# A change to a kernel

A Trainium2 kernel in raw Bass. Each change is traced through the code before it is run; then its result is given, and at the end why.

## The inputs

From the reference program:

~~~python
D_MODEL = 1024
BATCH = 1
SEQ = 1024
DEPTH = 2
GRID_W = 64
CTX_LEN = 256
EPS = 1e-6
NEG = -1e30
Q_BLOCK = 128
ROPE_DIM = 64
ROPE_THETA = 10000.0
A_HEADS = 8
A_KV_HEADS = 2
A_HEAD_DIM = ROPE_DIM
A_WINDOW = 128
B_HEADS = 4
B_HEAD_DIM = ROPE_DIM
C_HEADS = 4
C_Q_RANK = 256
C_KV_RANK = 128
C_NOPE_DIM = 128
C_ROPE_DIM = ROPE_DIM
C_V_DIM = 128
D_HEADS = 8
D_HEAD_DIM = 64
D_WIN_ROWS = 8
D_WIN_COLS = 16
MIX_EVEN = A_HEADS * A_HEAD_DIM + B_HEADS * 2 * B_HEAD_DIM
MIX_ODD = C_HEADS * C_V_DIM + D_HEADS * D_HEAD_DIM
EVEN_SPLITS = (A_HEADS * A_HEAD_DIM, A_KV_HEADS * A_HEAD_DIM, A_KV_HEADS * A_HEAD_DIM, B_HEADS * 2 * B_HEAD_DIM, B_HEADS * 2 * B_HEAD_DIM, B_HEADS * 2 * B_HEAD_DIM, MIX_EVEN)
ODD_SPLITS = (C_Q_RANK, C_KV_RANK, C_ROPE_DIM, D_HEADS * D_HEAD_DIM, D_HEADS * D_HEAD_DIM, D_HEADS * D_HEAD_DIM, MIX_ODD)
IN_EVEN = sum(EVEN_SPLITS)
IN_ODD = sum(ODD_SPLITS)
DEPTH_2 = 1
PLE_DIM = 256
HEAD_DIM = 64
ATTN_WIDTH = D_MODEL // 2
SSM_GROUP = 16
def setup_inputs(seed=0):
    out = dict(first_inputs(seed))
    for name, value in second_inputs(seed + 1).items():
        if name != "x":
            out[name + "_2"] = value
    return out
def setup_inputs(seed=0):
    import zlib
    import numpy as np
    out = dict(_drawn_inputs(seed))
    spreads = {}
    factors = {'ev_norm_g': 8.0,
     'ev_b_ada': 3.395,
     'ev_a_sink': 8.0,
     'ev_b_lambda': 8.0,
     'ev_b_subln_g': 8.0,
     'od_norm_g': 8.0,
     'od_b_ada': 4.978,
     'od_c_q_norm_g': 8.0,
     'od_c_kv_norm_g': 8.0,
     'od_d_rpb': 8.0,
     'final_norm_g': 3.056,
     'mix_norm_2': 8.0,
     'q_norm_2': 8.0,
     'k_norm_2': 8.0,
     'lambda_re_2': 64.0,
     'lambda_im_2': 55.016,
     'log_dt_2': 57.976,
     'b_re_2': 64.0,
     'b_im_2': 64.0,
     'c_re_2': 64.0,
     'c_im_2': 64.0,
     'b_glu_2': 40.836,
     'ple_norm_2': 64.0,
     'p_2': 2.893,
     'w_ple_gate_2': 4.329,
     'w_ple_proj_2': 2.895}
    for name, (base, spread) in spreads.items():
        noise = np.random.default_rng([zlib.crc32(name.encode()), seed]).standard_normal(out[name].shape)
        drawn = base * np.exp(spread * noise) if base else spread * noise
        out[name] = jnp.asarray(drawn.astype(out[name].dtype))
    for name, factor in factors.items():
        out[name] = (out[name] * factor).astype(out[name].dtype)
    return out
~~~

## The kernel

This version passes the check below. Parts that the changes do not touch are left out, as marked.

~~~python
import math
from contextlib import ExitStack
import numpy as np
import concourse.bass as bass
from concourse import mybir
F32 = mybir.dt.float32
ACT = mybir.ActivationFunctionType
ALU = mybir.AluOpType
AX_X = mybir.AxisListType.X
P = 128
D = 1024
KC = D // P
S = 1024
L = 256
NT = S // P
NTC = (S + L) // P
# ... lines 17 to 87 left out
def build(nc, io, out):
    x, ctx_in = io["x"][0], io["ctx"][0]
    ctx = ExitStack()
    with ctx:
# ... lines 92 to 118 left out
        RP = sb("RP", 7168)
# ... lines 120 to 149 left out
        s_weight_sums = sem("weight_combinations_ready")
# ... lines 151 to 270 left out
        def kview(ap):
            return ap.rearrange("(k p) c -> p k c", p=P)
# ... lines 273 to 278 left out
        def plan_ada(w_ada, layer, part, with_ctx):
            return {"kind": "ada", "w_ada": w_ada, "layer": layer, "part": part, "w": [], "steps": [],
                    "chunks": 4 if part == "cols" else 2,
                    "conditions": 2 if with_ctx and part == "rows" else 1}
        def plan_ada_chunk(a):
            j = len(a["w"]) + (0 if a["part"] == "cols" else 4)
            step = {"n": None, "fill": None, "turned": []}
            if len(a["w"]) < a["chunks"]:
                first = a["layer"] == 0 and a["part"] == "cols"
                n = new_weights(kview(a["w_ada"][:, j * 512:(j + 1) * 512]), KC, 512, slot=2 + j if first else None)
# ... lines 289 to 389 left out
        def new_quad(slab, rows):
            q = {"slab": slab, "rows": rows}
            for name in ("p1", "p2", "p6", "p7", "p5", "p4", "p3"):
                q[name] = main.new("act" if name == "p1" else "dve")
            if slab["n"] is not None:
                weights[slab["n"]]["last"] = q["p3"]
# ... lines 396 to 421 left out
        def plan_seven(kind, src, tiles, dst, plain, pieces, sums_at, first_at, y=None, gain=None, back=False, turned_by=None, ahead=(),
                       ahead_sums=None, in_classes=False):
            n = new_weights(src, KC, 512)
            turns = 0 if kind == "copy" else 4
            side = "dve" if kind == "rope" else "act"
            r = {"kind": kind, "w": n, "dst": dst, "turns": turns, "lhs": "h", "gain": gain, "y": y, "tiles": [], "back": back,
                 "plain": [], "seven": [], "slab": new_slab(n, pieces), "first_at": first_at, "ahead": ahead,
                 "in_classes": in_classes}
            def tile(t):
                return {"t": t, "m": None, "hook": None, "jobs": [], "needs": None}
            def number_turn(j):
                if turns:
                    j["f"] = turn.new(turned_by or ("act" if j["t"] % 2 else "dve"))
                    j["st"] = new_stage(j["f"])
            if kind == "gate":
                first = len(y_free)
                y_free.extend([None] * len(tiles))
            for t in tiles[:plain]:
                j = tile(t)
                j["m"] = main.new(side)
                number_turn(j)
                r["plain"].append(j)
                r["tiles"].append(j)
            for t in tiles[plain::2]:
                a, b = tile(t), tile(t + 1)
                at = 2048 * (row_pairs[0] % 2)
                home = sums_at[:, at:at + 2048]
                if ahead and t == tiles[-2]:
                    for u in ahead:
                        number_scores_ahead(u)
                    home = home if ahead_sums is None else ahead_sums
                view = home.rearrange("p (i k t) -> p i k t", i=4, k=4)
                q = new_quad(r["slab"], new_rows(hT3, t, t + 1, [view[:, i] for i in range(4)]))
                q["a"], q["b"] = a, b
                for j in (b, a) if kind == "qknorm" else ():
                    j["rq"] = new_rms()
                number_turn(b)
                number_turn(a)
                r["seven"].append(q)
                r["tiles"] += [a, b]
            if kind == "gate":
                y_free[first:] = [(s_stage, j["st"] + 1) for j in r["tiles"]]
            return r
# ... lines 465 to 641 left out
        def plan_out_pairs(w_out, tiles, yT, src, dst, kind, gain, modulated, schedule, pieces, sums_at):
            ws = [new_weights(kview(w_out[:, 512 * j:512 * j + 512]), KC, 512) for j in range(2)]
# ... lines 644 to 685 left out
        stages = []
        with_ctx, tokens = list(range(NTC)), list(range(NT))
# ... lines 688 to 697 left out
        stages += [even_cols, plan_norm(with_ctx, 0, True)]
# ... lines 699 to 720 left out
        first_proj = plan_first(kview(we[:, 0:512]), with_ctx, qaT)
# ... lines 722 to 735 left out
        for t in with_ctx:
            for hp in range(4):
                pieces, tiles = banded_pieces(t, lambda t, lo, hi: mask_window[:, (lo - t + 1) * P:(hi - t + 1) * P])
                pairs.append({"t": t, "hp": hp, "first": hp == 0, "last": hp == 3, "pieces": pieces, "key_tiles": tiles,
                              "qk": [[(qaT[64 * a:64 * a + 64, hp, t * P:(t + 1) * P], kaT[64 * a:64 * a + 64, hp // 2, :])
                                      for a in range(2)]],
                              "v": va, "vc": [64 * (hp // 2)] * 2, "y": 128 * hp, "to": y_window[:, :, t * P:(t + 1) * P]})
        stages.append(plan_proj(kview(we[:, 512:768]), KC, 256, "kv_window", [8, 9] + tokens, (kaT, va), turns=2,
                                ahead=pairs[0], ahead_at=8))
        stages.append(plan_pairs("window", pairs, HD ** -0.5, [even_rows]))
        qbT, kbT, vb = q_view(0, 4, 1280), q_view(5120, 4, 1280), q_view(10240, 10, 512)
        homes = [[RX[:, 1024 * i:1024 * i + 1024] for i in range(3)], [RP[:, 4096 + 1024 * i:5120 + 1024 * i] for i in range(3)]]
        pairs = []
        for t in with_ctx:
            k0 = 0 if t < NT else S
            for h in range(4):
                pairs.append({"t": t, "hp": h, "first": h == 0, "last": h == 3, "pieces": short_first(k0, S + L - k0),
                              "key_tiles": list(range(k0 // P, NTC)),
                              "qk": [[(qbT[b:b + 64, h, t * P:(t + 1) * P], kbT[b:b + 64, h, :]) for b in (0, 64)]],
                              "v": vb, "vc": [128 * h], "y": 128 * h, "to": y_even[t * P:(t + 1) * P, 512:1024]})
        stages += [plan_seven(kind, kview(we[:, 768 + 512 * j:1280 + 512 * j]), with_ctx, dst_j, (2, 0, 0)[j], homes[j % 2],
                              RP[:, 0:4096], RQ[:, 15360:15616], turned_by="act",
                              ahead=pairs[:2] if kind == "copy" else (), ahead_sums=RP[:, 5120:7168])
                   for j, (kind, dst_j) in enumerate((("rope", qbT), ("rope", kbT), ("copy", vb)))]
        att_diff = plan_pairs("diff", pairs, HD ** -0.5, [odd_cols])
        stages.append(att_diff)
        yT = q_view(0, 8, 1280)
        at = lambda home, *cs: [home[:, c:c + 1024] for c in cs]
        columns = [at(RQ, 10240, 11264, 12288, 13312), at(RQ, 14336, 15360) + at(RX, 0, 1024)]
        gate_homes = RP[:, 2048:6144], RP[:, 6144:6400]
        stages.append(plan_across(kview(we[:, 2304:2816]), yT[:, 0:4, :], columns, *gate_homes, y_window, inverse_window, True, False,
                                  att_diff["context"]))
        att_diff["next"] = stages[-1]
        stages.append(plan_seven("gate", kview(we[:, 2816:3328]), with_ctx, yT[:, 4:8, :], 0, at(RQ, 10240, 11264, 12288),
                                 *gate_homes, (y_even, 512), gain="subln"))
        first_group = [((4, 1), 0, 2), ((5, 0), 0, 2), ((5, 1), 0, 2), ((6, 0), 0, 2)]
        def out_sums_at(y):
            def at(p):
                v = hT3[:, :, S:S + L] if p == 1 else y[:, :, 256 * (p - 2):256 * (p - 1)]
                v = v.rearrange("p (k h) (q t) -> p h q k t", h=2, q=2)
                return [v[:, i // 2, i % 2] for i in range(4)]
            return at
        out_pieces = [[RQ[:, 10240 + 1024 * i:11264 + 1024 * i] for i in range(3)], [RQ[:, 13312 + 1024 * i:14336 + 1024 * i] for i in range(3)]]
        out_groups = [((2, 0, 2), 0, 2), ((2, 1, 0), 0, 2), ((2, 1, 1), 0, 2), ((2, 1, 2), 0, 2)]
        stages.append(plan_out_pairs(io["ev_w_out"][0], with_ctx, yT, None, x_mid, "gated", 1, True,
                                     out_groups + [((4, 0, 2), 1, 2), ((4, 1, 0), 1, 2), ((4, 1, 1), 1, 2), ((4, 1, 2), 1, 2)],
                                     out_pieces, out_sums_at(yT)))
        out_even = stages[-1]
        wo = io["od_w_in"][0]
        qnT, vm, kpT = q_view(0, 4, 1024), q_view(9216, 10, 512), RQ[:, 14336:15616]
        queries_turned = RQ[:, 5120:6144].rearrange("p (h k r) -> p h k r", h=4, k=2)
        keys_turned = RQ[:, 6144:6656].rearrange("p (h r) -> p h r", h=4)
        absorbed = RQ[:, 6656:7680].rearrange("p (h k r) -> p h k r", h=4, k=2)
        qpT = RX[:, 0:2048].rearrange("p (a b) -> p a b", a=2)
        cqT = RP[:, 0:2048].rearrange("p (a b) -> p a b", a=2)
        ckvT = q_view(7680, 1, 1280)
        gs = out_even["groups"]
        turns_odd = planned([(i, gs[2], 2 if i == 0 else 1) for i in range(7)])
        stages.append(plan_proj(kview(wo[:, 0:448]), KC, 448, "latent_in", with_ctx, (cqT, ckvT, kpT), turns=4,
                                jobs=turns_odd, needs={0: gs[1], 8: gs[2]}, absorb_at={3: 3, 5: 2}))
        wqb = io["od_c_w_qb"][0]
        wkvb = io["od_c_w_kvb"][0]
        latent_in = stages[-1]
        plain_queries = plan_direct(kview(wqb), 2, [192 * h for h in range(4)], S, qnT, rhs="cq")
        w_kv = new_weights(kview(wkvb), 1, 1024, slot=3)
        weights[w_kv].update(before=None, nth=2)
        pairs = []
        for t in tokens:
            for hp in range(2):
                pairs.append({"t": t, "hp": hp, "first": hp == 0, "last": hp == 1, "pieces": full_pieces(0, S + L),
                              "key_tiles": list(range(NTC)),
                              "qk": [[(qpT[64 * a:64 * a + 64, hp, t * P:(t + 1) * P], kpT[64 * a:64 * a + 64, :])
                                      for a in range(2)],
                                     [(qnT[:, 2 * hp + a, t * P:(t + 1) * P], ckvT[:, 0, :]) for a in range(2)]],
                              "v": vm, "vc": [256 * hp, 256 * hp + 128], "y": 256 * hp, "to": y_odd[t * P:(t + 1) * P, 0:512]})
        stages.append(plain_queries)
        stages.append(plan_proj(None, 2, 768, "rope_part", tokens, qpT, turns=2, lhs="cq", w=plain_queries["w"],
                                beside={"w": w_kv, "lhs": "ckv", "dst": vm},
                                beside_at={2: [0, 1], 3: [2], 4: [3, 4], 5: [5], 6: [6, 7], 7: [8, 9]}, ahead=pairs[0], ahead_at=3))
        att_latent = plan_pairs("latent", pairs, 192 ** -0.5, [odd_rows])
        stages.append(att_latent)
        qdT, kdT, vd = q_view(0, 4, 1024), q_view(4096, 4, 1280), q_view(9216, 10, 512)
        columns = [[RQ[:, 9216 + 1024 * i:10240 + 1024 * i] for i in range(4)],
# ... lines 819 to 825 stand in the diff
        bias_tables = [[RX[:, 0:896], RX[:, 896:1792]], [RX[:, 1792:2688], RS[:, 1024:1920]]]
        def grid_bias(lane, hp):
            def table(t, lo, hi):
                b = bias_tables[hp % 2][lane]
                return b[:, 384:640] if t == 0 else b[:, 640:896] if t == NT - 1 else b[:, 0:384]
            return table
        pairs = []
        for hp in range(4):
            for t in tokens:
                pieces, tiles = banded_pieces(t, lambda t, lo, hi: [grid_bias(a, hp)(t, lo, hi) for a in range(2)])
                pairs.append({"t": t, "hp": hp, "first": t == 0, "last": t == NT - 1, "pieces": pieces, "key_tiles": tiles,
                              "qk": [[(qdT[64 * a:64 * a + 64, hp, t * P:(t + 1) * P], kdT[64 * a:64 * a + 64, hp, :])
                                      for a in range(2)]],
                              "v": vd, "vc": [128 * hp, 128 * hp + 64], "y": 128 * t, "to": y_grid[:, hp, :]})
        att_grid = plan_pairs("grid", pairs, HD ** -0.5)
        stages.append(att_grid)
        yT2 = q_view(0, 8, 1024)
        at = lambda home, *cs: [home[:, c:c + 1024] for c in cs]
        columns = [at(RX, 0, 1024) + at(RQ, 12288, 13312), at(RQ, 14336, 8192, 9216, 11264)]
        stages.append(plan_seven("gate", kview(wo[:, 1984:2496]), tokens, yT2[:, 0:4, :], 2, at(RQ, 8192, 9216, 11264),
                                 *gate_homes, (y_odd, 0), back=True))
        stages.append(plan_across(kview(wo[:, 2496:3008]), yT2[:, 4:8, :], columns, *gate_homes, y_grid, inverse_grid, False, True))
        out_pieces = [[RQ[:, c:c + 1024] for c in cs] for cs in ((8192, 9216, 11264), (12288, 13312, 14336))]
        out_groups = [((2, 1, 0), 0, 2), ((2, 1, 1), 0, 2), ((2, 1, 2), 0, 2), ((3, 0, 2), 0, 2)]
        stages.append(plan_out_pairs(io["od_w_out"][0], tokens, yT2, x_mid, x_out, "final", 2, False, out_groups,
                                     out_pieces, out_sums_at(yT2)))
        out_odd = stages[-1]
        gs = out_odd["groups"]
        gs[1]["side"] = "act"
        turns_mix = planned([(2, gs[1], 4), (3, gs[1], 4)])
        w2 = io["w_in_2"][0]
        qT, kT, vl = q_view(4096, 4, 1024), q_view(8192, 4, 1024), q_view(12288, 8, 512)
        u_ssm = RQ[:, 0:4096].rearrange("p (g s c) -> p g s c", g=32, s=8)
        stages += [prep,
                   plan_proj(kview(w2[:, 1024:1536]), KC, 512, "copy", tokens[:4], vl, side="act",
                             jobs=turns_mix, needs={0: gs[0]}),
                   plan_proj(kview(w2[:, 2048:2560]), KC, 512, "ssm_in", tokens, u_ssm, side="act", lhs="h8",
                             hooks={1: "c", 2: "end", 5: "toeplitz"}, needs={0: gs[1]}),
                   ]
        stages[-2]["tiles"][2]["turned_behind"] = (1, 3, 5, 7)
        stages[-2]["tiles"][3]["turned_behind"] = (0, 2, 4, 6)
        mask_dilated = RM[:, 0:832]
        far_values = [[RX[:, 512 * i:512 * i + 512] for i in range(4)],
                      [RX[:, 2048:2560], RX[:, 2560:3072], RP[:, 3072:3584], RP[:, 3584:4096]]]
        pairs = []
        for t in tokens:
            for hp in range(4):
                far = 32 * (t - 1) if t >= 3 else 0
                key_tiles = [t - 1, t] if far else list(range(t + 1))
                w = far + P * len(key_tiles)
                end = 448 if far else 832
                pieces = [{"at": 0, "k0": P * key_tiles[0], "w": w, "far": far, "add": mask_dilated[:, end - w:end]}]
                pairs.append({"t": t, "hp": hp, "first": hp == 0, "last": hp == 3, "pieces": pieces, "far": far,
                              "key_tiles": key_tiles,
                              "qk": [[(qT[64 * a:64 * a + 64, hp, t * P:(t + 1) * P], kT[64 * a:64 * a + 64, hp, :])
                                      for a in range(2)]],
                              "v": vl, "vc": [128 * hp, 128 * hp + 64], "y": 128 * hp, "to": y_dil[:, :, t * P:(t + 1) * P]})
        stages += [plan_seven(kind, kview(w2[:, c:c + 512]), ts, dst_j, 0, homes[j % 2], RP[:, 0:4096], YR[:, 0:256],
                                   gain=gain, turned_by="act", ahead=pairs[:2] if kind == "copy" else (),
                                   in_classes=dst_j is qT)
                        for j, (kind, c, ts, dst_j, gain) in enumerate((("qknorm", 0, tokens, qT, 0), ("qknorm", 512, tokens, kT, 1),
                                                                        ("copy", 1024, tokens[4:], vl, None)))]
        dilated_queries, dilated_values = stages[-3], stages[-1]
        for q in dilated_queries["seven"][:2]:
            q["rows"]["after"] = (q["rows"]["ready"] - 1) % 2
        att_dil = plan_pairs("dilated", pairs, HD ** -0.5)
        stages.append(att_dil)
        ssm = {"kind": "ssm", "gates": [], "attention": [], "send": [], "quads": []}
        gate_w = [new_weights(kview(w2[:, c:c + 512]), KC, 512) for c in (2560, 1536)]
        def plan_gate():
            n = len(ssm["gates"])
            e = {"n": n, "w": gate_w[0], "m": main.new("act"), "a": None, "t": n}
            ssm["gates"].append(e)
            weights[e["w"]]["last"] = e["m"]
        token_columns = [new_columns(hT3[:, :, 512 * g:512 * g + 512], [RP[:, c:c + 1024] for c in (4096, 5120, 6144)])
                         for g in range(2)]
        gate_rows = []
        for b, home in ((1, gate[:, 0:2048]), (0, RQ[:, 2048:4096])):
            block = [w_buf(gate_w[1])[:, :, 256 * b + P * j:256 * b + P * j + P] for j in range(2)]
            view = home.rearrange("p (i k t) -> p i k t", i=4, k=4)
# ... lines 906 to 951 left out
        for j in range(2):
            n = new_weights(kview(io["w_ple_gate_2"][0][:, 512 * j:512 * j + 512]), KC, 512)
# ... lines 954 to 995 left out
        def weight_sums(slab):
            w = slab["w"]
            pieces = [p if len(p.shape) == 3 else p.rearrange("p (k c) -> p k c", k=4) for p in slab["pieces"]]
# ... lines 999 to 1028 left out
        PROJ = ("rope", "kv_window", "copy", "gate", "latent_in", "rope_part", "qknorm", "ssm_in")
# ... lines 1030 to 1129 left out
        def _(sp):
            row = lambda ap, n: ap.rearrange("(a n) -> a n", a=1).broadcast_to([P, n])
            for n in range(n_weights):
# ... lines 1133 to 1141 left out
                if n == gate_w[1]:
                    main.wait_full(sp, dilated_values["seven"][-1]["p3"])
                    main.wait_drained(sp, dilated_values["seven"][0]["p3"])
# ... lines 1145 to 1171 left out
        def _(gp):
# ... lines 1173 to 1210 left out
            for si, st in enumerate(stages):
# ... lines 1212 to 1231 left out
                elif k == "ssm_prep":
# ... lines 1233 to 1241 left out
                    for i in [q["rows"]["after"] for q in dilated_queries["seven"][:2]]:
# ... lines 1243 to 1346 left out
                elif k == "gate":
                    for j in st["tiles"]:
# ... lines 1349 to 1355 left out
                        if stages[si + 2]["kind"] == "final" and t == 3:
                            load_ssm_parameters()
                elif k in ("gated", "final", "plain"):
# ... lines 1359 to 1377 left out
                    for i, j in enumerate(ts):
                        if st["gated_here"] and i == 0:
                            for n in range(4, 7):
                                load_y_and_gate(ts[n])
                            gp.dma_start(w_proj, kview(io["w_ple_proj_2"][0])).then_inc(s_pw, 16)
# ... lines 1383 to 1390 left out
                elif k == "ssm":
# ... lines 1392 to 1437 left out
                    gp.dma_start(wglu, kview(io["w_glu_2"][0])).then_inc(s_wglu, 16)
# ... lines 1439 to 1462 left out
        def _(pe):
# ... lines 1464 to 1498 left out
            def seven_products(p, spots, behind=lambda: None):
                slab, rows = p["slab"], p["rows"]
                w, a, b = slab["w"], rows["a"], rows["b"]
                t1, t2, t3, t4 = weight_sums(slab)
# ... lines 1503 to 1512 left out
                pe.wait_ge(s_weight_sums, slab["ready"])
# ... lines 1514 to 1718 left out
            for si, st in enumerate(stages):
# ... lines 1720 to 1834 left out
                elif k in PROJ:
# ... lines 1836 to 1838 left out
                    for j in st["plain"] if "seven" in st else st["tiles"]:
# ... lines 1840 to 1882 left out
                    if "seven" in st:
                        to_turn = [None, unturned] if unturned is not None else carried
                        unturned = None
                        for p in st["seven"]:
# ... lines 1887 to 1890 left out
                            if p is st["seven"][-1] and st["ahead"]:
# ... lines 1892 to 1901 left out
                        elif k == "copy":
                            copied.append((main, p["p3"]))
                        if stages[si + 1]["kind"] == "final":
# ... lines 1905 to 1909 left out
                    if unturned is not None and stages[si + 1]["kind"] not in PROJ and k != "kv_window":
# ... lines 1911 to 1916 left out
                    if k in ("copy", "kv_window"):
# ... lines 1918 to 2301 left out
        def vector_ssm(dve, st, step, sig, drained, fence, mark, combined_weights, combined_rows, gate_quad):
# ... lines 2303 to 2309 left out
            for q, (fr, fi) in enumerate(st["send"]):
# ... lines 2311 to 2314 left out
                si = main.bank(fi).rearrange("p (r m) -> p r m", r=4)
# ... lines 2316 to 2318 left out
                tt(ta, ei[:, rs, :], si, M)
                tt(vst[1][:, rs, :], er[:, rs, :], si, M)
# ... lines 2321 to 2341 left out
            for i in range(4):
                combined_weights(st["columns"][0], i)
            combined_rows(st["rows"][0])
            def second_rows(spot):
                if spot == 0:
                    combined_rows(st["rows"][1])
            gate_quad(st["quads"][0], second_rows)
            gate_quad(st["quads"][1], lambda spot: None)
            for i in range(4):
                combined_weights(st["columns"][1], i)
# ... lines 2352 to 2371 left out
        def _(dve):
# ... lines 2373 to 2535 left out
            def combined_rows(rows):
                if rows.get("n") is not None:
                    wait_weights(dve, rows["n"])
                if rows.get("after") is not None:
                    dve.wait_ge(s_kept[3 + rows["after"]], 16)
                s = rows["view"]
                (a11, a12), (a21, a22) = rows["a"], rows["b"]
                step(tt(s[0], a21, a22, ALU.add))
                tt(s[2], a11, a21, ALU.subtract)
                step(tt(s[1], s[0], a11, ALU.subtract))
                sig(tt(s[3], a12, s[1], ALU.subtract), s_row_sums)
            def combined_weights(slab, i):
                w = slab["w"]
                b11, b12, b21, b22 = w[:, 0:4, 0:256], w[:, 0:4, 256:512], w[:, 4:8, 0:256], w[:, 4:8, 256:512]
                t1, t2, t3, t4 = weight_sums(slab)
                if i == 0:
                    if slab["n"] is not None:
                        wait_weights(dve, slab["n"])
                    last = tt(t3, b22, b12, ALU.subtract)
                elif i == 1:
                    last = tt(t2, t3, b11, ALU.add)
                elif i == 2:
                    last = tt(t4, b21, t2, ALU.subtract)
                else:
                    last = tt(t1, b12, b11, ALU.subtract)
                sig(last, s_weight_sums)
                fence()
# ... lines 2563 to 2615 left out
            def out_pairs(st, product):
# ... lines 2617 to 2632 left out
                def rows_combined(pair):
# ... lines 2634 to 2637 left out
                    combined_rows(pair["rows"])
# ... lines 2639 to 2647 left out
                for p, pair in enumerate(pairs):
# ... lines 2649 to 2653 left out
                    for c in range(2):
                        if p == 0:
                            for i, j in enumerate(pair["tiles"]):
# ... lines 2657 to 2663 left out
                                if i == 0:
                                    for n in range(3):
                                        combined_weights(st["slabs"][c], n)
                                    if c == 0 and not plain:
                                        combined_rows(pairs[1]["rows"])
                                else:
                                    combined_weights(st["slabs"][c], 3)
# ... lines 2671 to 2721 left out
            def seven_sums(st, p, nxt, pieces, to_turn, g):
# ... lines 2723 to 2730 left out
                def between(spot):
                    if spot:
                        return
                    if nxt:
                        combined_rows(nxt["rows"])
                    for s, i in pieces:
                        combined_weights(s, i)
                    for x in to_turn:
                        if turn.side[x[1]["f"]] == "dve":
                            turned(*x)
                quarters(p, so_a, so_b, st["first_at"], lambda: free(a), lambda: free(b), between)
                if st["kind"] == "gate":
                    mark(s_tile_sum)
                    gates_seen[0] += 1
                    dve.wait_ge(s_tile_silu, gates_seen[0])
                    gated_y(st, b, g + 1)
                elif st["kind"] == "rope":
                    rotated(so_b, b)
                elif st["kind"] == "qknorm":
                    head_squares(so_b, b)
                last_quarter(p, so_a)
                if st["kind"] == "gate":
                    mark(s_tile_sum)
                    gates_seen[0] += 1
                    dve.wait_ge(s_tile_silu, gates_seen[0])
                    gated_y(st, a, g)
                elif st["kind"] == "rope":
                    rotated(so_a, a)
                elif st["kind"] == "qknorm":
                    head_squares(so_a, a)
                    heads_normed(so_b, b)
                    heads_normed(so_a, a)
            carried = []
            unturned = None
            for si, st in enumerate(stages):
                k = st["kind"]
                if k == "norm":
                    for j in st["tiles"][1:4:2]:
                        first_squares(j)
                    for j in st["tiles"][:4]:
                        norm_tile(j)
                    vectors_turned()
                    for q in range(4):
                        if q:
                            first_modulation(q)
                        first_scales(q)
                        normed_groups(st["jobs"][2 * q:2 * q + 2])
                        if q == 0:
                            lambda_sums()
                        if q == 2:
                            for j in st["tiles"][4:7]:
                                norm_tile(j)
                    mark(s_mod)
                    mods[0] += 1
                    dve.wait_ge(s_mod, mods[0])
                    norm_tile(st["tiles"][7])
                    dve.wait_ge(s_tabs, 16 * 3)
                elif k in ("gated", "final", "plain"):
                    if k == "final":
                        dve.wait_ge(s_mask, 32)
                    def product(j):
                        i = j["at"]
                        dve.wait_ge(s_yg[i % 3], 32 * (i // 3 + 1))
                        sig(tt(y_tile(i), y_tile(i), gate_tile(i), ALU.mult), s_prod)
                    out_pairs(st, product)
                elif k == "crossed":
                    main.wait_full(dve, st["context"][0])
                    for i in range(4):
                        combined_weights(st["columns"][0], i)
                    for n in st["w"]:
                        wait_weights(dve, n)
                    combined_rows(st["rows"][0])
                    for b in (1, 3):
                        f = st["context"][b]
                        main.wait_full(dve, f)
                        drained(main, dve.tensor_copy(st["dst"][1][:, b, S:S + L], main.bank(f)[:, 0:L]), f)
                    for i, q in enumerate(st["quads"]):
                        def between(spot):
                            if spot == 0 and i in (0, 2, 3):
                                combined_rows(st["rows"][i or 1])
# ... lines 2811 to 2818 stand in the diff
                        for i in range(4):
                            combined_weights(st["columns"][0], i)
                        combined_rows(st["rows"][0])
                    def gated_columns_of(b, g, e, so):
                        dve.wait_ge(s_scaled, e["ready"])
                        if st["back"]:
                            cut = lambda v: v.rearrange("p (b r c) -> p b r c", b=4, r=16)
                            o = st["dst"][:, b, :].rearrange("p (r b c) -> p b r c", r=16, b=8)[:, 4 * g:4 * g + 4]
                            sig(tt(o, cut(so), cut(y_stage(e["g"])), ALU.mult), s_gated)
                        else:
                            sig(tt(so, so, y_stage(e["g"]), ALU.mult), s_gated)
                    for i, q in enumerate(st["quads"]):
                        (b, g, for_b), (a, _, for_a) = q["halves"]
                        if st["back"]:
                            so_a, so_b = gate[:, 1024:1536], gate[:, 1536:2048]
                        else:
                            so_a, so_b = [st["dst"][:, v, 512 * g:512 * g + 512] for v in (a, b)]
                        def between(spot):
                            if spot:
                                return
                            if i == 0:
                                combined_rows(st["rows"][1])
                                for x in carried:
                                    if turn.side[x[1]["f"]] == "dve":
                                        turned(*x)
                            if i < 2:
                                for n in (2 * i, 2 * i + 1):
                                    combined_weights(st["columns"][1], n)
                            elif nxt:
                                if i == 3:
                                    combined_rows(nxt["seven"][0]["rows"])
                                for n in (2 * i - 4, 2 * i - 3):
                                    combined_weights(nxt["slab"], n)
                        quarters(q, so_a, so_b, st["first_at"], fence, fence, between)
                        mark(s_tile_sum)
                        last_quarter(q, so_a)
                        mark(s_tile_sum)
                        if i == 0:
                            for n, e in enumerate(st["context_loads"]):
                                for b in (2 * n, 2 * n + 1):
                                    if b < st["ahead"]:
                                        dve.wait_ge(s_context_gate, b + 1)
                                    else:
                                        main.wait_drained(dve, st["context"][b])
                                dve.wait_ge(s_scaled, e["ready"])
                                o = st["dst"][:, 2 * n:2 * n + 2, S:S + L]
                                sig(tt(o, o, y_stage(e["g"]).rearrange("p (b c) -> p b c", b=2), ALU.mult), s_gated)
                        for args, so in (((b, g, for_b), so_b), ((a, g, for_a), so_a)):
                            gates_seen[0] += 1
                            dve.wait_ge(s_tile_silu, gates_seen[0])
                            gated_columns_of(*args, so)
                    y_g[0] += len(st["loads"])
                    carried = []
                elif k == "direct":
                    for e in st["fills"]:
                        if main.side[e["m"]] == "dve":
                            main.wait_full(dve, e["m"])
                            drained(main, dve.tensor_copy(st["dst"][:, e["b"], e["t0"]:e["t0"] + e["n"]],
                                                          main.bank(e["m"])[:, 0:e["n"]]), e["m"])
                elif st is first_proj:
                    for j in st["tiles"]:
                        f, t = j["m"], j["t"]
                        main.wait_full(dve, f)
                        stage_free(j["st"])
                        so = stage_slot(j["st"])
                        if t < NT:
                            sig(rope(main.bank(f), 8, so, t, f), s_stage)
                        else:
                            drained(main, dve.tensor_copy(so, main.bank(f)), f)
                            mark(s_stage)
                        if t == 3:
                            for n in (8, 9):
                                norm_tile(first_norm["tiles"][n])
                        normed_groups(j["jobs"])
                elif k in PROJ:
                    if k == "latent_in":
                        dve.wait_ge(s_rope, 32)
                    for j in st["plain"] if "seven" in st else st["tiles"]:
                        f, t = j["m"], j["t"]
                        def first_sums():
                            main.wait_full(dve, f)
                            if j is st["plain"][0]:
                                for i in range(3):
                                    combined_weights(st["slab"], i)
                                combined_rows(st["seven"][0]["rows"])
                            else:
                                combined_weights(st["slab"], 3)
                        if "seven" in st and (k != "rope" or j is st["plain"][1]):
                            first_sums()
                        if k in ("copy", "ssm_in"):
# ... lines 2909 to 2956 left out
                        if "seven" in st and k == "rope" and j is st["plain"][0]:
# ... lines 2958 to 2962 left out
                        if j.get("ahead"):
                            u = j["ahead"]
                            for c, pc in enumerate(u["pieces"]):
                                for lane in range(2):
# ... lines 2967 to 2974 left out
                                    drained(ring, dve.tensor_tensor_reduce(
                                        pair_slot(stages[si + 1], u, lane)[:, pc["at"]:pc["at"] + pc["w"]], ring.bank(f)[:, 0:pc["w"]],
                                        add, -stages[si + 1]["scale"], start, ALU.add, ALU.min,
                                        mins[:, 0, lane, c:c + 1]), f)
                    if "seven" in st:
                        to_turn = [unturned] if unturned is not None else carried
                        unturned = None
                        other = stages[si + 1] if "seven" in stages[si + 1] else None
                        across = stages[si + 1] if stages[si + 1]["kind"] == "across" else None
                        for i, p in enumerate(st["seven"]):
                            m = len(st["seven"])
                            slab = across["columns"][0] if across else other["slab"] if other else None
                            pieces = [(slab, c) for c in range(4 * i // m, 4 * (i + 1) // m)] if slab else []
                            nxt = st["seven"][i + 1] if i + 1 < m else {"rows": across["rows"][0]} if across else other["seven"][0] if other else None
                            if i + 1 == m and st["ahead"]:
                                att = stages[si + 1]
# ... lines 2991 to 3013 left out
                    if k == "ssm_in":
                        first = stages[si + 1]
                        for i in range(4):
                            combined_weights(first["slab"], i)
# ... lines 3018 to 3020 left out
                        combined_rows(first["seven"][0]["rows"])
                    if unturned is not None and stages[si + 1]["kind"] not in PROJ:
# ... lines 3023 to 3167 left out
                elif k == "ssm":
# ... lines 3169 to 3181 left out
                    vector_ssm(dve, st, step, sig, drained, fence, mark, combined_weights, combined_rows, gate_quad)
                elif k == "ple":
# ... lines 3184 to 3192 left out
                    for p, pair in enumerate(pairs):
                        a, b = pair["tiles"]
                        for c in range(2):
                            if p == 0:
                                for i, j in enumerate(pair["tiles"]):
# ... lines 3198 to 3200 left out
                                    if i == 0:
                                        for n in range(3):
                                            combined_weights(st["slabs"][c], n)
                                        if c == 0:
                                            combined_rows(pairs[1]["rows"])
                                    else:
                                        combined_weights(st["slabs"][c], 3)
                                continue
                            so_a, so_b = [RS[:, 1024 * c + 512 * i:1024 * c + 512 * i + 512] for i in range(2)]
                            def between(spot):
                                if spot == 0 and c == 1 and p + 1 < len(pairs):
                                    combined_rows(pairs[p + 1]["rows"])
# ... lines 3213 to 3222 left out
        def _(act):
# ... lines 3224 to 3298 left out
            for st in stages:
                heads = [j for p in st["seven"] for j in (p["b"], p["a"])] if st["kind"] == "qknorm" else st.get("tiles", [])
# ... lines 3301 to 3355 left out
            for si, st in enumerate(stages):
                k = st["kind"]
                if other_set and k not in ("gate", "across", "ssm", "ssm_prep", "ple", "ada", "copy", "ssm_in"):
# ... lines 3359 to 3459 left out
                elif k in PROJ:
# ... lines 3461 to 3467 left out
                    for j in st["plain"] if "seven" in st else st["tiles"]:
# ... lines 3469 to 3471 left out
                        if k == "copy":
# ... lines 3473 to 3505 left out
                        if st.get("ahead") and st["tiles"][st["ahead_at"] + 1] is j:
                            u, final = st["ahead"], len(st["ahead"]["pieces"]) - 1
                            for lane in range(2):
                                u["pieces"][final]["rings"][lane].wait_drained(act, u["pieces"][final]["m"][lane])
                                w, total = u["w"], sums[:, 0, lane:lane + 1]
                                if k == "kv_window":
                                    act.wait_ge(s_sink, 1)
                                    w, total = w + 1, sums_of(stages[si + 1])[:, lane * NTC:lane * NTC + 1]
                                pr = pair_slot(stages[si + 1], u, lane)[:, 0:w]
# ... lines 3515 to 3519 left out
                    if "seven" in st:
                        to_turn = [unturned] if unturned is not None else carried
                        unturned = None
                        for p in st["seven"]:
                            if p is st["seven"][-1] and st["ahead"]:
                                exponentials_ahead(stages[si + 1], st["ahead"][0])
# ... lines 3526 to 3528 left out
                        if "seven" not in stages[si + 1] and stages[si + 1]["kind"] != "across":
# ... lines 3530 to 3533 left out
                    if unturned is not None and stages[si + 1]["kind"] not in PROJ:
# ... lines 3535 to 3730 left out
def kernel(**inputs):
# ... lines 3732 to 3735 left out
    for name, a in list(inputs.items()) + list(shape_constants().items()):
        a = np.ascontiguousarray(a)
        arrays[f"in_{name}"] = a
        io[name] = nc.dram_tensor(f"in_{name}", a.shape, mybir.dt.from_np(a.dtype), kind="ExternalInput").ap()
# ... lines 3740 to 3743 left out
~~~

## The check

Each version is built for the chip and then run in the instruction-level simulator with its race detector on. The run must end, and the outputs must be finite and agree with the reference within bounds. A version can fail by a data race, a semaphore race, a deadlock, NaN or inf, wrong values, a read of memory that it has not written, or a refusal by the build. The simulator fills memory that was never written with NaN and refuses most reads of bytes that still belong to an earlier tile.

## Change 1, to the kernel above

~~~diff
--- before.py
+++ after.py
@@ -819,7 +819,7 @@
                    [RQ[:, 13312 + 1024 * i:14336 + 1024 * i] for i in range(3)] + [RP[:, 6144:7168]]]
         stages.append(plan_crossed([kview(wo[:, 448:960]), kview(wo[:, 960:1472])], [qdT, kdT], columns,
                                    [RP[:, c:c + 2048] for c in (0, 2048, 4096, 0)], RS[:, 768:1024]))
-        stages.append(plan_seven("copy", kview(wo[:, 1472:1984]), with_ctx, vd, 2,
+        stages.append(plan_seven("copy", kview(wo[:, 1472:1984]), with_ctx, vd, 0,
                                  [RP[:, 4096 + 1024 * i:5120 + 1024 * i] for i in range(3)], RP[:, 0:4096], RS[:, 768:1024]))
         mask_grid, mask_rows = RM[:, 0:384], RM[:, 384:512]
         rpb_rows = RS[:, 0:768]
@@ -2811,8 +2811,15 @@
                             if spot == 0 and i < 2:
                                 for n in (2 * i, 2 * i + 1):
                                     combined_weights(st["columns"][1], n)
+                            if spot == 0 and i == 7:
+                                for n in range(2):
+                                    combined_weights(stages[si + 1]["slab"], n)
+                            if spot == 0 and i == 6:
+                                combined_rows(stages[si + 1]["seven"][0]["rows"])
                         quarters(q, *q["to"], st["first_at"], fence, fence, between)
                         last_quarter(q, q["to"][0])
+                    for n in range(2, 4):
+                        combined_weights(stages[si + 1]["slab"], n)
                 elif k == "across":
                     nxt = stages[si + 1] if "seven" in stages[si + 1] else None
                     if st["context"]:
~~~

### Trace

1. The hunks, in order.
   - The `vd` copy stage goes from `plain=2` to `plain=0`: ten tiles as five pairs, not two plain tiles and four pairs. It touches the slab pieces `RP[4096:7168]`, row sums `RP[0:4096]`, `RS[768:1024]`, the `main` numbering and the parity of `row_pairs`.
   - The crossed branch gains sums 0 and 1 of the copy slab at quad 7, the copy's first rows at quad 6, and sums 2 and 3 after the quads.

2. Who makes the copy's sums now? Formerly `first_sums()` ran inside `for j in st["plain"]`: three sums and the first rows on tile 0, the fourth on tile 1. With `plain` empty this never runs. The hunk issues n=0,1 at i=7 and n=2,3 after the loop: four sums in all. The first rows are issued once, at i=6. Later rows come from `if nxt: combined_rows(nxt["rows"])`, pairs 1 to 4. Total five rows for five pairs, so no count is missing or doubled.

3. Does signalling order match numbering? Crossed columns 0 come before its quads, columns 1 at i=0,1, then the copy slab. Rows run 0,1,2,3 at start, i=0,2,3, then the copy rows at i=6. Both sequences follow plan order. `pe.wait_ge(s_weight_sums, slab["ready"])` needs values that DVE reaches before its own copy stage. No circular wait appears there.

4. Could the weight load deadlock? `wait_weights` for the copy sits at i=7. The crossed stage holds two weights. Row 0 is retired early enough for row 3 to reuse row 0's home at i=3, which suggests that the first weight is finished halfway through. The copy's load can then precede quad 7 if it takes that slot. The slot rule and the crossed `last` assignment are left out; the printed code shows no cycle.

5. Which row home does the first pair use? The crossed homes are `RP[0:2048]`, `[2048:4096]`, `[4096:6144]` and `[0:2048]`. If the copy took `[0:2048]` at i=6, row 3 could be overwritten before quad 7. Counting rows: rope 4, rope 5, copy 5 gives 14; even across 2 gives 16; even gate 5 gives 21; even output, whose pair 0 is plain, 4 gives 25; crossed 4 gives 29. The expression `(q["rows"]["ready"] - 1) % 2` fits a home chosen from this same count. Count 29 is odd, so `at = 2048` and the home is `RP[2048:4096]`, row 1's home. The increment itself is left out.

6. Is row 1 still read at i=6? Columns 1 are complete after i=1; row 2 is made at i=2 and row 3 at i=3 over row 0. That fits order r0,r1,r0,r1 and then r2,r3 in quads 4 to 7. DVE has consumed quad 3's products by then. The Trainium skill's TensorE page states that MATMULs start and end in program order, so a full later product covers earlier reads. The suspicion closes under this order.

7. Do the slab pieces overlap live operands at i=7? Sums 0 and 1 are `t3` and `t2`; two of the three pieces lie over row 2's `RP[4096:6144]`, and the third is columns 1's `RP[6144:7168]`. If quads 4 to 7 are r2,r3,r2,r3, row 2 is finished before spot 0 of quad 7. Delaying n=2,3 until after `last_quarter` protects the third piece. The piece order in `weight_sums` and the quad list are left out, so this remains the narrowest point.

8. Same-engine dependencies: `t2` reads `t3`, `t4` reads `t2`. `combined_weights` ends with `fence()`, between the calls too. `combined_rows` uses `step` on its dependent sums. All operands are SBUF on DVE; no new PSUM input arises.

9. `vd` is `RQ[9216:14336]`, over both crossed column homes. Its first write follows a copy-quad product, itself behind every crossed matmul on PE. `RS[768:1024]` is shared by crossed and copy as `first_at`; the passing even across stage hands the same `first_at` directly to a zero-plain gate. The ACT wait is left out.

10. Parity after the copy flips: 34 rows instead of 33. Odd gate and across alternate in `RP[2048:6144]`, clear of their RX/RQ columns. Dilated queries derive `after` from `ready`; both gpsimd and `combined_rows` use that field, so labels follow the flip. The final dilated copy now ends in `RP[2048:4096]`, under `far_values` at `RP[3072:4096]`. The load itself is left out; no printed line proves a race.

11. Seven more products minus two plain tiles shifts `main` by five numbers; banks, fills and drains use numbered accessors. The forecast is a pass. The riskiest access is the i=7 write into `RP[4096:7168]`, ordered by quad 6's consumed products and by leaving sums 2 and 3 until after the quads. The remaining doubts are the unseen piece order and the parity flip.

Verdict before the run: it passes the check (chance of passing: 68 in 100).

### Result

The version passed the check.

## Why change 1 passed

A near version failed with a data race:

~~~text
RaceCondition: Single-core race (core 0)
WRITE(RP) without proper synchronization with prior op READ(RP) which is PE instruction #5445, but this WRITE is only synchronized with PE instructions through #5444.
Prior Instruction I-8637 :  PE Matmult wait:S[main_read_dve]>=778 out=[dt.float32@psum_set+1024:[[4096, 128], [1, 256]]] in=[dt.float32@RQ_set+14336:[[16384, 128], [1, 256]], dt.float32@RP_set+5120:[[7168, 128], [1, 128]]] start_tensor_calc=True stop_tensor_calc=False tile_size=(128, 128) tile_position=(0, 0) 
[cut]
~~~

From that version to this one:

~~~diff
--- before.py
+++ after.py
@@ -2812,8 +2812,8 @@
                                 for n in (2 * i, 2 * i + 1):
                                     combined_weights(st["columns"][1], n)
-                            if spot == 0 and i == 6:
+                            if spot == 0 and i == 7:
                                 for n in range(2):
                                     combined_weights(stages[si + 1]["slab"], n)
-                            if spot == 0 and i == 7:
+                            if spot == 0 and i == 6:
                                 combined_rows(stages[si + 1]["seven"][0]["rows"])
                         quarters(q, *q["to"], st["first_at"], fence, fence, between)
~~~

The riskiest place is the early making of the copy slab's sums inside the crossed stage. The slab's pieces are `RP[4096:7168]`. Row 2's home is `RP[4096:6144]`, and the last piece of columns 1 is `RP[6144:7168]`. The line that keeps the first two sums safe is `if spot == 0 and i == 7:`.

The near version made those sums at `i == 6`. Its message names PE instruction #5445, which reads `RP_set+5120` beside `RQ_set+14336`. The first is `s[2]` of row 2 (4096 + 2 × 512), and the second is the second piece of columns 1 (13312 + 1024). The write was ordered only through #5444. So row 2 was still to be read with columns 1, very likely by quad 6. The part of the message shown does not print the writing instruction. Of the two swapped calls only `combined_weights` can reach that address: the copy's row sums lie in `RP[0:4096]`, its slab pieces in `RP[4096:7168]`.

At `i == 7` the vector engine has gone through quad 6's sums, so those reads are behind it. Sums 2 and 3 stay after the loop, past `last_quarter` of quad 7. The copy's first rows can go at `i == 6` because their home, by the row count, is row 1's `RP[2048:4096]`.

The deciding rule is in the message: a write must be synchronized with the earlier PE read of the same bytes. The simulator settles nothing about timing on the chip (not run).

The trace in hindsight. The forecast was right. Step 7 decided it: the pieces lie over row 2, and quad 6 must be finished first. Its assumed order r2, r3, r2, r3 fits the near message, where row 2 meets columns 1. 

The weight slot in step 4, the row-counter increment in steps 5 and 10, the quad list in step 6, the piece order in step 7 and the ACT wait in step 9 rested on left-out lines. The end home in step 10 also depends on whether the output pairs advance `row_pairs`. The pass settles that neither the parity flip nor the load order failed under the checker. It does not show which homes were used.

To carry over. When the next stage's operand sums are moved into a stage still running, list the homes they overwrite and find the last product that reads each home; place the write only after a wait that covers that product.
